# A change to a kernel

A Trainium2 kernel in raw Bass. Each change is traced through the code before it is run; then its result is given, and at the end why.

## The inputs

From the reference program:

~~~python
D_MODEL = 1024
BATCH = 1
SEQ = 512
DEPTH = 1
POOL_WIDTH = D_MODEL // 2
POOL_WINDOWS = (2, 4, 8, 16)
N_POOL_GROUPS = len(POOL_WINDOWS)
POOL_GROUP = POOL_WIDTH // N_POOL_GROUPS
HEAD_DIM = 64
N_HEADS = (D_MODEL // 2) // HEAD_DIM
N_KV = 2
HEADS_PER_KV = N_HEADS // N_KV
Q_WIDTH = N_HEADS * HEAD_DIM
KV_WIDTH = N_KV * HEAD_DIM
CMP_STRIDE = 16
CMP_BLOCK = 2 * CMP_STRIDE
CMP_HIDDEN = 4 * HEAD_DIM
SLC_BLOCK = 64
N_SELECT = 16
WINDOW = 512
Q_BLOCK = SLC_BLOCK
ALIBI_MAX = 8.0
MIX_SIZES = (POOL_WIDTH, Q_WIDTH, KV_WIDTH, KV_WIDTH, KV_WIDTH, KV_WIDTH, KV_WIDTH, KV_WIDTH, 3 * N_HEADS, 2 * D_MODEL)
MIX_IN = sum(MIX_SIZES)
V_SLOTS = (3, 5, 7)
D_FF = 2816
ALPHA = (2.0 * DEPTH) ** 0.25
BETA = (8.0 * DEPTH) ** -0.25
LN_EPS = 1e-5
NEG = -1e30
FORCE = 1e9
kernel_name = 'hybrid_pool_nsa_macaron_block'
~~~

The reference program's inputs, by name, type and shape:

~~~text
x: float32 [1, 512, 1024]
c: float32 [1, 1024]
ln_in_g: float32 [1024]
ln_in_b: float32 [1024]
w_ada: float32 [1, 1024, 9216]
b_ada: float32 [1, 9216]
ffn1_w_in: float32 [1, 1024, 5632]
ffn1_w_out: float32 [1, 2816, 1024]
ln1_g: float32 [1, 1024]
ln1_b: float32 [1, 1024]
w_mix_in: float32 [1, 1024, 3864]
pool_w: float32 [1, 4, 128, 128]
pool_scale: float32 [1, 512]
cmp_pos_k: float32 [1, 32, 64]
cmp_k_w1: float32 [1, 2048, 256]
cmp_k_w2: float32 [1, 256, 64]
cmp_pos_v: float32 [1, 32, 64]
cmp_v_w1: float32 [1, 2048, 256]
cmp_v_w2: float32 [1, 256, 64]
w_branch_a: float32 [1, 512, 1024]
w_branch_b: float32 [1, 512, 1024]
w_mix_out: float32 [1, 1024, 1024]
ln2_g: float32 [1, 1024]
ln2_b: float32 [1, 1024]
ffn2_w_in: float32 [1, 1024, 5632]
ffn2_w_out: float32 [1, 2816, 1024]
ln3_g: float32 [1, 1024]
ln3_b: float32 [1, 1024]
~~~

## The kernel

This version passes the check below. Parts that the changes do not touch are left out, as marked.

~~~python
import math
from contextlib import ExitStack
import numpy as np
import concourse.bass as bass
from concourse import mybir
F32 = mybir.dt.float32
F32R = mybir.dt.float32r
ALU = mybir.AluOpType
ACT = mybir.ActivationFunctionType
AX = mybir.AxisListType
P = 128
D = 1024
T = 512
KT = D // P
TT = T // P
F = 2816
FT = F // P
HEADS, HEAD = 8, 64
GROUPS = 2
HPG = HEADS // GROUPS
STRIDE = 16
N_CMP = T // STRIDE - 1
# ... lines 23 to 27 left out
NEG = -1e30
EPS = 1e-5
ALPHA = 2.0 ** 0.25
# ... lines 31 to 44 left out
C_BADA, C_LNG, C_LNB, C_PSCALE, C_C = 0, 72, 104, 136, 140
N_COLS = 148
LNS = 4
P_OFF = [0, 128, 384, 768]
P_LEN = 1280
# ... lines 50 to 56 stand in the diff
O_HHI = O_X + 4 * KT * T
O_HLO = O_HHI + 4 * KT * T
O_RAW = O_HLO + 4 * KT * T
# ... lines 60 to 62 left out
O_ACC = O_ADARAW + 3 * 2048
O_SCR = O_ACC + 3 * 4096
O_REGION = O_SCR + 4 * 2048
O_CONST = O_REGION + 2 * FT * 4 * T
# ... lines 67 to 73 stand in the diff
            return nc.alloc_sbuf_tensor_at(name, shape, dt, offset=offset)
        ctx.enter_context(nc.sbuf_tensor("whole", [P, 53200], F32))
        X = at("X", [P, KT, T], O_X)
        h_hi = at("h_hi", [P, KT, T], O_HHI, F32R)
        h_lo = at("h_lo", [P, KT, T], O_HLO, F32R)
# ... lines 79 to 81 left out
        ada_raw = at("ada_raw", [P, 3, 512], O_ADARAW)
        acc = at("acc", [P, 3, 1024], O_ACC)
        scr = at("scr", [P, 4, T], O_SCR)
# ... lines 85 to 91 stand in the diff
        V = at("V", [P, 2, TT, P], R + 12288)
        vT = at("vT", [P, 2, T], R + 16384)
        w1v = at("w1v", [P, PAIRS, 256], R)
# ... lines 95 to 119 left out
        ident = at("ident", [P, P], o)
        ones = at("ones", [P, P], o + 512)
        VC = at("VC", [P, P], o + 1024)
        colv = at("colv", [P, N_COLS], o + 1536)
        ada = at("ada", [P, 72], o + 2144)
        mod = at("mod", [P, 6, 8], o + 2432)
        cact = at("cact", [P, 8], o + 2624)
# ... lines 127 to 131 left out
        colp = at("colp", [P, 24], o + 4480)
        assert o + 4576 <= 229344
        psum = ctx.enter_context(nc.psum_tensor("psum", [P, 8, T], F32))
        def bank(n, w=T):
            return psum[:, n, 0:w]
        def sem(name):
            return ctx.enter_context(nc.semaphore(name))
        raw_landed = [sem(f"raw_landed{i}") for i in range(2)]
        ada_landed = [sem(f"ada_landed{i}") for i in range(3)]
        ada0_landed = [sem(f"ada0_landed{i}") for i in range(KT)]
# ... lines 142 to 147 left out
        split_done = sem("split_done")
        panels_used = sem("panels_used")
# ... lines 150 to 152 left out
        ada_acc_start = sem("ada_acc_start")
        ada_cols = sem("ada_cols")
        ada_taken = sem("ada_taken")
        dve_chain = sem("dve_chain")
        act_chain = sem("act_chain")
        s_added = sem("s_added")
        q_added = sem("q_added")
        sq_done = sem("sq_done")
        stats_ready = sem("stats_ready")
# ... lines 162 to 168 stand in the diff
        std_done = sem("std_done")
        mod_ready = sem("mod_ready")
        scaled = sem("scaled")
        xhat_done = sem("xhat_done")
        h_made = sem("h_made")
        h_hi_done = sem("h_hi_done")
        h_split = sem("h_split")
        x_scaled = sem("x_scaled")
        z_done = sem("z_done")
        tanh_done = sem("tanh_done")
        gated = sem("gated")
        hidden_made = sem("hidden_made")
        act_hi_done = sem("act_hi_done")
        act_split = sem("act_split")
        kv_blocks = sem("kv_blocks")
        act_evac = sem("act_evac")
# ... lines 185 to 225 left out
        N_ADA = {1: 6, "mix": 6, 2: 2}
# ... lines 227 to 236 left out
        def _(sp):
            def panel(p, src, width=1024, slot=None):
                need(sp, split_done, p - 1)
                sp.dma_start(raw[:, slot, 0:width], src).then_inc(raw_landed[slot], 16)
            def ada_unit(phase, step, q):
                u = ADA_BASE[phase] + N_ADA[phase] * step + q
                need(sp, ada_used, u - (2 if N_ADA[phase] == 6 else 1))
                col = (ADA_CHUNK[phase] + q // 2) * 1024 + (q % 2) * 512
                sp.dma_start(ada_raw[:, q % 3, :], ada_w[step, :, col:col + 512]).then_inc(
# ... lines 246 to 264 stand in the diff
                    step(it, False)
                ob = base + IN_PANELS
                with sp.Fori(0, 2) as it:
                    for m4 in range(4):
                        off = 0
                        for j, kn in enumerate(OUT_SPLIT):
                            i = 3 * m4 + j
                            panel(ob + 12 * it + i,
                                  ffn_out[n - 1, 4 * it + m4, :, off * P:(off + kn) * P],
                                  width=kn * P, slot=i % 2)
                            off += kn
# ... lines 276 to 285 stand in the diff
                p = B_MIX + i
                if name == "poolw":
                    panel(p, pool_w[:, :], width=512, slot=p % 2)
                else:
                    panel(p, mix_w[k8, :, :], slot=p % 2)
# ... lines 291 to 298 left out
            for i in range(3 * KT):
                branch_panel(i + 2)
                for q in range(2 * (i % 3), 2 * (i % 3) + 2):
                    ada_unit("mix", i // 3, q)
            for m in range(KT):
# ... lines 304 to 311 stand in the diff
        def _(gp):
            gp.memset(ones[:, :], 1.0).then_inc(memset_done, 1)
            def split(p, slot):
                gp.wait_ge(split_hi, p + 1)
                gp.tensor_tensor(w_lo[:, slot, :], raw[:, slot % 2, :], w_hi[:, slot, :].bitcast(F32),
                                 ALU.subtract).then_inc(split_done, 1)
            def splits(start, end):
# ... lines 319 to 321 left out
                with gp.Fori(head, tail) as it:
                    for slot in range(4):
                        split(4 * it + slot, slot)
                for p in range(4 * tail, end):
# ... lines 326 to 342 stand in the diff
                ws = slice(kk * P, (kk + 1) * P)
                pe.matmul(o_, w_hi[:, wslot, ws], xh, start=first, stop=False)
                pe.matmul(o_, w_hi[:, wslot, ws], xl, start=False, stop=False)
                return pe.matmul(o_, w_lo[:, wslot, ws], xh, start=False, stop=last)
            def panel_over_h(p, wslot, b, h_wait=None):
                pe.wait_ge(split_done, p + 1)
                for k in range(KT):
                    if h_wait is not None:
# ... lines 351 to 364 stand in the diff
                    for t in range(TT):
                        ins = pe.transpose(psum[:, 6 + i, t * P:(t + 1) * P],
                                           scr[:, i, t * P:(t + 1) * P], ident[:, :])
                    ins.then_inc(stats_ready, 1)
                for i in range(2):
                    pe.wait_ge(rows_made, 2 * L + i + 1)
# ... lines 371 to 403 stand in the diff
                                k += 1
                            ins.then_inc(panels_used, 1)
                out_tiles(0)
                out_tiles(1)
                pe.wait_ge(ada_taken, ada0 + N_ADA[n] // 2)
                norm_stats(1 if n == 1 else 3)
# ... lines 410 to 426 stand in the diff
                n = MIX8.index(name)
                b = n % 2
                if n in (2, 3):
                    pe.wait_ge(kv_blocks, 4 * (n - 1))
                if n > 3:
                    pe.wait_ge(act_evac, n - 3)
                p = pidx[name]
                panel_over_h(p, p % 4, b, h_wait)
# ... lines 435 to 464 left out
            pe.wait_ge(act_evac, MIX8.index("gate") - 1)
# ... lines 466 to 471 left out
            pe.wait_ge(act_evac, MIX8.index("q3") - 1)
# ... lines 473 to 561 left out
            for m in range(KT):
# ... lines 563 to 574 left out
                pe.wait_ge(split_done, p + 1)
# ... lines 576 to 579 left out
                for k in range(4):
                    ins = product(bank(b + 3), p % 4, 4 + k, o_hi[:, k, :], o_lo[:, k, :], k == 0, k == 3)
                ins.then_inc(panels_used, 1)
            pe.wait_ge(br_mixed, KT)
            pe.wait_ge(ada_used, ADA_BASE["mix"] + 8 * N_ADA["mix"])
# ... lines 585 to 591 stand in the diff
                for k in range(KT):
                    if m == 0:
                        pe.wait_ge(br_split, k + 1)
# ... lines 595 to 601 stand in the diff
        def _(act):
            chain = [0]
            def link(ins):
                chain[0] += 1
                ins.then_inc(act_chain, 1)
                act.wait_ge(act_chain, chain[0])
            def split(p, slot, filled):
                act.wait_ge(raw_landed[slot % 2], 16 * filled)
                need(act, panels_used, p - 3)
                act.activation(w_hi[:, slot, :], raw[:, slot % 2, :], ACT.Copy).then_inc(split_hi, 1)
            todo = [0]
            def split_before(used):
                while todo[0] < min(used + 3, N_PANELS):
                    p = todo[0]
                    split(p, p % 4, p // 2 + 1)
                    todo[0] += 1
            def wait_used(used):
                split_before(used)
                act.wait_ge(panels_used, used)
            def square(L, m):
# ... lines 622 to 624 left out
                else:
                    act.wait_ge(z_done, 8 * (L - 1) + m + 1)
                if m >= 2:
                    act.wait_ge(q_added, 7 * L + max(m - 2, 1))
                act.activation(scr[:, 2 + m % 2, :], X[:, m, :], ACT.Square).then_inc(sq_done, 1)
# ... lines 630 to 671 stand in the diff
                act.wait_ge(hidden_made, cb + FT)
                act.activation(act_hi[:, FT - 1, :], scr[:, (FT - 1) % 2, :], ACT.Copy).then_inc(act_hi_done, 1)
            act.dma_start(colv[:, :], cols[:, :]).then_inc(cols_landed, 16)
            act.dma_start(ident[:, :], ident_in[:, :]).then_inc(const_landed, 16)
# ... lines 676 to 679 left out
            act.activation(cact[:, :], colv[:, C_C:C_C + 8], ACT.Tanh, scale=0.5).then_inc(c_tanh, 1)
# ... lines 681 to 689 left out
            act.wait_ge(panels_used, B_MIX)
# ... lines 691 to 696 left out
            def taken(name):
                return B_MIX + MIX.index(name) + 1
            def k8_bank(name):
                return MIX8.index(name) % 2
            for g in range(4):
                wait_used(taken(f"u{g}"))
# ... lines 703 to 706 left out
                act.activation(pads[:, g % 2, 16:528], bank(k8_bank(f"u{g}")), ACT.Copy).then_inc(act_evac, 1)
                if g >= 1:
                    act.wait_ge(pool_delta, g + 1)
                    act.activation(pool_hi[:, g - 1, :], pads[:, 2 + (g - 1) % 2, 16:528],
# ... lines 711 to 724 stand in the diff
                wait_used(taken(f"q{j}"))
                act.activation(qT[:, j, :], bank(k8_bank(f"q{j}")), ACT.Copy, scale=HEAD ** -0.5).then_inc(act_evac, 1)
            act.wait_ge(cmp_shifted, 1)
            act.activation(Pc[:, :, :, 0:N_CMP], Pc[:, :, :, 0:N_CMP], ACT.Exp).then_inc(cmp_exp, 1)
            for br, name in enumerate(("kslc", "kwin")):
                wait_used(taken(name))
                act.activation(kT[:, br, :], bank(k8_bank(name)), ACT.Copy).then_inc(act_evac, 1)
            for g in range(4):
                act.wait_ge(pool_mixed, g + 1) if g < 3 else wait_used(taken("poolw"))
                act.activation(pool_hi[:, g, :], bank(4 + g % 2), ACT.Copy,
                               scale=colv[:, C_PSCALE + g:C_PSCALE + g + 1]).then_inc(poolout_hi, 1)
            for v, name in enumerate(("vslc", "vwin")):
                wait_used(taken(name))
                act.activation(vT[:, v, :], bank(k8_bank(name)), ACT.Copy).then_inc(act_evac, 1)
# ... lines 739 to 745 left out
            def take_turned(u):
                if u >= 2:
                    act.wait_ge(o_made, u - 1)
                for gi in (0, 2):
# ... lines 750 to 752 left out
                    act.activation(PT[:, u % 2, off:off + w], bank(PT_BANK[gi], w), ACT.Copy).then_inc(turned_act, 1)
            def take_head(h):
                j, g = h % HPG, h // HPG
                act.wait_ge(o_made, 2 * h + 2)
                act.activation(o_hi[64 * g:64 * g + 64, j, :], psum[64 * g:64 * g + 64, 6 + h % 2, :],
                               ACT.Copy).then_inc(o_hi_done, 1)
# ... lines 759 to 766 left out
            for m in range(KT):
                b = 4 * (m % 2)
                for q in range(2):
# ... lines 770 to 772 left out
                    act.activation(tab[:, m % 2, q, :], bank(b + q), ACT.Tanh, scale=0.5).then_inc(br_tanh, 1)
                act.wait_ge(br_mixed, m + 1)
                act.activation(mixed_hi[:, m, :], tab[:, m % 2, 0, :], ACT.Copy).then_inc(br_hi, 1)
# ... lines 776 to 787 left out
        def _(dve):
            chain = [0]
            def link(ins):
                chain[0] += 1
                ins.then_inc(dve_chain, 1)
                dve.wait_ge(dve_chain, chain[0])
# ... lines 794 to 806 left out
            def squares(L, m):
# ... lines 808 to 813 left out
                dve.tensor_tensor(scr[:, 1, :], a, scr[:, 2 + m % 2, :], ALU.add).then_inc(q_added, 1)
            def modulation(b, chunk):
# ... lines 816 to 819 left out
                dve.tensor_tensor(ada[:, 8 * chunk:8 * chunk + 8], colp[:, 0:8],
                                  colv[:, C_BADA + 8 * chunk:C_BADA + 8 * chunk + 8],
                                  ALU.add).then_inc(ada_taken, 1)
            def norm_columns(L):
                g = colv[:, C_LNG + 8 * L:C_LNG + 8 * L + 8]
                b = colv[:, C_LNB + 8 * L:C_LNB + 8 * L + 8]
                if L < 3:
                    sh = ada[:, 24 * L:24 * L + 8]
                    sc = ada[:, 24 * L + 8:24 * L + 16]
                    link(dve.tensor_scalar(mod[:, 5, :], sc, 1.0, None, ALU.add))
                    dve.tensor_tensor(mod[:, 0, :], mod[:, 5, :], g, ALU.mult)
                    link(dve.tensor_tensor(mod[:, 1, :], mod[:, 5, :], b, ALU.mult))
                    dve.tensor_scalar(mod[:, 2, :], g, ALPHA, None, ALU.mult)
                    dve.tensor_scalar(mod[:, 3, :], b, ALPHA, None, ALU.mult)
                    dve.tensor_tensor(mod[:, 1, :], mod[:, 1, :], sh, ALU.add).then_inc(mod_ready, 1)
                else:
                    dve.tensor_scalar(mod[:, 2, :], g, 1.0, None, ALU.mult)
                    dve.tensor_scalar(mod[:, 3, :], b, 1.0, None, ALU.mult).then_inc(mod_ready, 1)
            def norm(L):
# ... lines 839 to 848 left out
                dve.tensor_scalar(st[:, 3, :], st[:, 3, :], 0.0, EPS, ALU.max, ALU.add).then_inc(var_done, 1)
# ... lines 850 to 856 left out
                for i, row in enumerate((5, 7)):
                    if i:
                        dve.wait_ge(stats_small, L + 1)
                    dve.tensor_tensor(scr[:, i, :].rearrange("p (t c) -> p t c", c=P),
                                      ident[:, :].rearrange("p (o c) -> p o c", o=1).broadcast_to([P, TT, P]),
# ... lines 862 to 876 stand in the diff
                dve.wait_ge(ada_landed[q % 3], 16 * ada_slot_count(phase, step, q))
                a = acc[:, q // 2, (q % 2) * 512:(q % 2) * 512 + 512]
                if isinstance(step, int):
                    sc = cact[:, step:step + 1]
                else:
                    sc = cact[:, bass.ds(step, 1)]
                if isinstance(step, int) and step == 0:
                    dve.tensor_scalar(a, ada_raw[:, q % 3, :], sc, None, ALU.mult).then_inc(ada_used, 1)
                else:
                    dve.wait_ge(ada_used, u - N_ADA[phase] + 1)
                    dve.scalar_tensor_tensor(a, ada_raw[:, q % 3, :], sc, a, ALU.mult, ALU.add).then_inc(ada_used, 1)
            def feed_forward(n):
                base, cb = in_base(n), chunk_base(n)
                def lo(c, b):
                    dve.wait_ge(act_hi_done, cb + c + 1)
                    if isinstance(c, int):
                        hi, lo_ = act_hi[:, c, :], act_lo[:, c, :]
                    else:
# ... lines 895 to 917 stand in the diff
                    chunk(it, 0, False)
                    chunk(it, 1, False)
# ... lines 920 to 926 stand in the diff
                        modulation(6, gate_chunk + m)
                    if m == 0:
                        dve.wait_ge(ada_taken, cols0 + 1)
                        link(dve.tensor_scalar(mod[:, 4, :], ada[:, 8 * gate_chunk:8 * gate_chunk + 8], factor,
                                               None, ALU.mult))
                    if m == 3:
                        dve.wait_ge(ada_taken, cols0 + chunks)
                        dve.wait_ge(x_scaled, 8 * L)
                        norm_columns(L)
                    dve.wait_ge(panels_used, used(m))
                    dve.wait_ge(x_scaled, 8 * (L - 1) + m + 1)
                    dve.scalar_tensor_tensor(X[:, m, :], bank(4 + m % 2), mod[:, 4, m:m + 1], X[:, m, :],
                                             ALU.mult, ALU.add).then_inc(z_done, 1)
                    if m >= 1:
                        squares(L, m - 1)
                    sums(L, m)
                squares(L, KT - 1)
# ... lines 944 to 975 stand in the diff
            norm(1)
            norm_tiles(1)
            def taken(name):
                return B_MIX + MIX.index(name) + 1
            dve.wait_ge(h_split, 16)
# ... lines 981 to 984 left out
            for kv, name in enumerate(("kc", "vc")):
                dve.wait_ge(panels_used, taken(name))
# ... lines 987 to 996 left out
            for g, w in enumerate(WINDOWS):
                dve.wait_ge(act_evac, g + 1)
# ... lines 999 to 1003 left out
                step = 2
# ... lines 1005 to 1014 left out
                dve.tensor_tensor(s[:, 16:32], head, u[:, 16:32], ALU.subtract).then_inc(pool_delta, 1)
                if g >= 1:
                    dve.wait_ge(pool_hi_done, g)
                    dve.tensor_tensor(pool_lo[:, g - 1, :], pads[:, 2 + (g - 1) % 2, 16:528],
                                      pool_hi[:, g - 1, :].bitcast(F32), ALU.subtract).then_inc(pool_split, 1)
            dve.wait_ge(pool_hi_done, 4)
            dve.tensor_tensor(pool_lo[:, 3, :], pads[:, 3, 16:528],
                              pool_hi[:, 3, :].bitcast(F32), ALU.subtract).then_inc(pool_split, 1)
# ... lines 1023 to 1029 left out
            dve.scalar_tensor_tensor(scr[0:CROWS, 0, :], sq, 1.0, hb, ALU.add, ALU.mult).then_inc(cmp_act, 1)
# ... lines 1031 to 1134 left out
            for m in range(KT):
# ... lines 1136 to 1139 left out
                for q in range(2):
                    dve.wait_ge(br_tanh, 2 * m + q + 1)
                    dve.scalar_tensor_tensor(tab[:, m % 2, q, :], tab[:, m % 2, q, :], 1.0, bank(b + 2 + q),
                                             ALU.add, ALU.mult).then_inc(br_gated, 1)
                dve.wait_ge(br_gated, 2 * m + 2)
                dve.tensor_tensor(tab[:, m % 2, 0, :], tab[:, m % 2, 0, :], tab[:, m % 2, 1, :],
                                  ALU.add).then_inc(br_mixed, 1)
# ... lines 1147 to 1155 left out
def _tiles(w):
    K, N = w.shape
    return np.ascontiguousarray(w.reshape(K // P, P, N // P, P).transpose(2, 1, 0, 3)).reshape(N // P, P, K)
def _constants():
# ... lines 1160 to 1163 left out
    end = np.arange(N_CMP) * STRIDE + 2 * STRIDE - 1
    d = t[:, None] - end[None, :]
    slopes = 2.0 ** -np.arange(1.0, HEADS + 1)
    cb = np.where(d[:, None, :] < 0, NEG, -slopes[None, :, None] * d[:, None, :]).astype(np.float32)
    cb = cb.reshape(TT, P, HEADS, N_CMP).transpose(1, 0, 2, 3)
# ... lines 1169 to 1174 left out
def _mixer_columns():
    q0, kv0, g0 = 512, 1024, 1792
    br0 = g0 + 24
    at = {f"u{g}": np.arange(P) + P * g for g in range(4)}
# ... lines 1179 to 1181 left out
        at[n] = np.arange(P) + kv0 + P * i
# ... lines 1183 to 1187 left out
def kernel(**inputs):
# ... lines 1189 to 1193 left out
    arrays = {}
    arrays["xT"] = np.ascontiguousarray(a["x"][0].T.reshape(KT, P, T).transpose(1, 0, 2))
    arrays["cols"] = np.ascontiguousarray(np.concatenate(
        [column(a["b_ada"][0])] + [column(v) for v in (a["ln_in_g"], a["ln1_g"][0], a["ln2_g"][0], a["ln3_g"][0],
# ... lines 1198 to 1205 stand in the diff
    padded = np.concatenate([a["w_mix_in"][0], np.zeros((D, 1), np.float32)], axis=1)
    arrays["mix_w"] = _tiles(padded[:, cols])
    arrays["pool_w"] = np.ascontiguousarray(a["pool_w"][0].transpose(1, 0, 2)).reshape(P, 4 * P)
    heads = np.concatenate([np.concatenate([np.arange(64) + 64 * j, np.arange(64) + 64 * (4 + j)]) for j in range(4)])
    arrays["branch_w"] = np.concatenate([_tiles(a["w_branch_a"][0]), _tiles(a["w_branch_b"][0][heads])], axis=2)
    arrays["mixout_w"] = _tiles(a["w_mix_out"][0])
    arrays["w1"] = np.stack([a[n][0].reshape(PAIRS, P, 256).transpose(1, 0, 2) for n in ("cmp_k_w1", "cmp_v_w1")])
    arrays["w2"] = np.ascontiguousarray(
        np.stack([a[n][0].reshape(HID_T, P, HEAD) for n in ("cmp_k_w2", "cmp_v_w2")]).transpose(2, 0, 1, 3))
    arrays["pos"] = np.ascontiguousarray(
        np.stack([a[n][0].reshape(PAIRS, P).T for n in ("cmp_pos_k", "cmp_pos_v")], axis=1))
    arrays.update(_constants())
    nc = _bacc.Bacc("TRN2", target_bir_lowering=False, num_devices=1)
    ins = {}
    for name in arrays:
# ... lines 1221 to 1227 stand in the diff
    return np.ascontiguousarray(got.reshape(D, T).T).reshape(1, T, D)
~~~

## The check

Each version is built for the chip and then run in the instruction-level simulator with its race detector on. The run must end, and the outputs must be finite and agree with the reference within bounds. A version can fail by a data race, a semaphore race, a deadlock, NaN or inf, wrong values, a read of memory that it has not written, or a refusal by the build. The simulator fills memory that was never written with NaN and refuses most reads of bytes that still belong to an earlier tile.

## Change 1, to the kernel above

~~~diff
--- before.py
+++ after.py
@@ -50,7 +50,10 @@
 PT_OFF = [0, 512, 896, 1152]
 PT_GROUPS = [[0], [1], [2, 3]]
 PT_BANK = [4, 5, 0]
-ADA_DIRECT = 3
+FIRST = 6
+FIRST_PANELS = [[0, 1], [], [2], [], [3], [4], [5], [6]]
+POOL_NORM = 5
+LAST_ORDER = [0, 1, 5, 2, 3, 6, 4, 7]
 UNITS = [(h, br) for h in range(HEADS) for br in range(2)]
 SBUF_BASE = 16512
 O_X = SBUF_BASE
@@ -67,7 +70,7 @@
 def need(eng, sem, value):
     if not isinstance(value, int) or value > 0:
         eng.wait_ge(sem, value)
-def build(nc, xT, cols, ada_w, ffn_in, ffn_out, mix_w, pool_w, branch_w, mixout_w,
+def build(nc, xT, cols, ada_w, ada1, ffn_in, ffn_out, mix_w, pool_w, branch_w, mixout_w,
           w1, w2, pos, ident_in, dist_in, cbias_in, cmask_in, icnt_in, out):
     with ExitStack() as ctx:
         def at(name, shape, offset, dt=F32):
@@ -85,7 +88,8 @@
         hbuf = at("hbuf", [P, KT, T], O_REGION + 20480)
         act_hi = at("act_hi", [P, FT, T], O_REGION, F32R)
         act_lo = at("act_lo", [P, FT, T], O_REGION + FT * 2048, F32R)
-        ada_start = at("ada_start", [P, KT, 2048], O_REGION)
+        ada_first = [at(f"ada_first{k}", [P, KT, 2 * P], O_REGION + (8192 * k if k < 2 else 20480 + 8192 * k))
+                     for k in range(KT)]
         R = O_REGION
         qT = at("qT", [P, 4, T], R)
         kT = at("kT", [P, 2, T], R + 8192)
@@ -162,7 +166,14 @@
         stats_small = sem("stats_small")
         rows_made = sem("rows_made")
         rows_ready = sem("rows_ready")
-        ada_direct = sem("ada_direct")
+        rows_copied = sem("rows_copied")
+        first_step = sem("first_step")
+        first_acc = sem("first_acc")
+        first_cols = sem("first_cols")
+        first_summed = sem("first_summed")
+        first_mod = sem("first_mod")
+        xhat_pool = sem("xhat_pool")
+        pool_scaled = sem("pool_scaled")
         cmp_turned = sem("cmp_turned")
         cmp_hidden_T = sem("cmp_hidden_T")
         var_done = sem("var_done")
@@ -246,19 +257,20 @@
                     ada_landed[q % 3], 16)
             def feed_forward(n):
                 base = in_base(n)
-                def step(it, with_ada, with_panels=True):
+                def step(it, with_ada, started=0):
                     for j in range(4):
                         c = 2 * it + 2 + j // 2
-                        if with_panels:
+                        if j >= started:
                             panel(base + 4 * it + 4 + j, ffn_in[n - 1, c, j % 2, :, :], slot=j % 2)
                         if with_ada:
                             per = N_ADA[n]
                             for q in ([0, 1], [2], [3, 4], [5])[j]:
                                 if q < per:
                                     ada_unit(n, it, q)
-                for j in range(2 if n == 1 else 0, 4):
-                    panel(base + j, ffn_in[n - 1, j // 2, j % 2, :, :], slot=j % 2)
-                step(0, True)
+                if n == 2:
+                    for j in range(4):
+                        panel(base + j, ffn_in[n - 1, j // 2, j % 2, :, :], slot=j % 2)
+                step(0, True, 3 if n == 1 else 0)
                 with sp.Fori(1, KT) as it:
                     step(it, True)
                 with sp.Fori(KT, FT // 2 - 1) as it:
@@ -276,10 +288,10 @@
             for i in range(4):
                 sp.dma_start(X[:, 2 * i:2 * i + 2, :], xT[:, 2 * i:2 * i + 2, :]).then_inc(
                     x_landed[i], 16)
-            for j in range(2):
-                panel(j, ffn_in[0, 0, j, :, :], slot=j)
             for k in range(KT):
-                sp.dma_start(ada_start[:, k, :], ada_w[k, :, 0:2048]).then_inc(ada0_landed[k], 16)
+                for p in FIRST_PANELS[k]:
+                    panel(p, ffn_in[0, p // 2, p % 2, :, :], slot=p % 2)
+                sp.dma_start(ada_first[k][:, :, :], ada1[k, :, :, :]).then_inc(ada0_landed[k], 16)
             feed_forward(1)
             k8 = 0
             for i, name in enumerate(MIX):
@@ -304,8 +316,8 @@
                 p = B_MIXOUT + m
                 panel(p, mixout_w[m, :, :], slot=p % 2)
             feed_forward(2)
-            for m in range(KT):
-                sp.wait_ge(x_scaled, 8 * 3 + m + 1)
+            for i, m in enumerate(LAST_ORDER):
+                sp.wait_ge(x_scaled, 8 * 3 + i + 1)
                 sp.dma_start(out[m, :, :], X[:, m, :]).then_inc(out_stored, 16)
             sp.wait_ge(out_stored, 16 * KT)
         @block.gpsimd
@@ -326,17 +338,24 @@
                     split(p, p % 4)
             start = 0
             for L, end in enumerate((B_FFN1, B_MIX, B_FFN2)):
-                if end:
+                if L:
                     splits(start, end + 3)
-                else:
-                    for p in range(3):
-                        split(p, p)
-                start = end + 3
+                start = end + 3 if L else FIRST + 1
                 for m in range(KT):
+                    if L == 0:
+                        for p in FIRST_PANELS[m]:
+                            split(p, p % 4)
                     gp.wait_ge(h_hi_done, 8 * L + m + 1)
                     gp.tensor_tensor(h_lo[:, m, :], hbuf[:, m, :], h_hi[:, m, :].bitcast(F32),
                                      ALU.subtract).then_inc(h_split, 1)
             splits(start, N_PANELS)
+            gp.wait_ge(z_done, 8 * 3)
+            for m in range(POOL_NORM, KT):
+                gp.wait_ge(rows_copied, 2 * 1 + 1)
+                gp.tensor_tensor(X[:, m, :], X[:, m, :], scr[:, 2, :], ALU.mult).then_inc(pool_scaled, 1)
+                gp.wait_ge(rows_copied, 2 * 1 + 2)
+                gp.wait_ge(pool_scaled, m - POOL_NORM + 1)
+                gp.tensor_tensor(X[:, m, :], X[:, m, :], scr[:, 3, :], ALU.subtract).then_inc(xhat_pool, 1)
         @block.tensor
         def _(pe):
             def product(o_, wslot, kk, xh, xl, first, last):
@@ -351,14 +370,22 @@
                         pe.wait_ge(h_split, h_wait + k + 1)
                     ins = product(bank(b), wslot, k, h_hi[:, k, :], h_lo[:, k, :], k == 0, k == KT - 1)
                 ins.then_inc(panels_used, 1)
-            def turn_modulation(s, b, count, taken=None):
-                if taken is not None:
-                    pe.wait_ge(ada_taken, taken)
+            def turn_modulation(s, b, taken):
+                need(pe, ada_taken, taken)
                 for m in range(8):
                     ins = pe.transpose(psum[:, b + m // 4, (m % 4) * P:(m % 4) * P + P],
                                        acc[:, s, m * P:(m + 1) * P], ident[:, :])
-                if count:
-                    ins.then_inc(ada_cols, 1)
+                ins.then_inc(ada_cols, 1)
+            def turn_first(k):
+                pe.wait_ge(first_acc, 2 * (k + 1))
+                if k == 0:
+                    pe.wait_ge(rows_copied, 2)
+                if k >= 2:
+                    pe.wait_ge(first_summed, k - 1)
+                for q in range(4):
+                    ins = pe.transpose(psum[:, 6 + k % 2, q * P:(q + 1) * P],
+                                       acc[:, k % 2, q * P:(q + 1) * P], ident[:, :])
+                ins.then_inc(first_cols, 1)
             def norm_stats(L):
                 for i, added in enumerate((s_added, q_added)):
                     pe.wait_ge(added, 7 * (L + 1))
@@ -371,33 +398,46 @@
                     pe.matmul(bank(6 + i), ones[:, :], scr[:, i, :], start=True, stop=True).then_inc(rows_ready, 1)
             def feed_forward(n):
                 base, cb = in_base(n), chunk_base(n)
-                def chunk(it, c2, first=False):
+                def chunk(it, c2, b):
                     c = 2 * it + c2
-                    need(pe, hidden_made, cb + c - 1)
+                    need(pe, hidden_made, cb + c - 1 if b == 2 * c2 else 0)
                     for gu in range(2):
-                        panel_over_h(base + 2 * c + gu, 2 * c2 + gu, 2 * c2 + gu,
-                                     (0 if n == 1 else 16) if first and gu == 0 else None)
-                chunk(0, 0, True)
-                chunk(0, 1)
-                with pe.Fori(1, FT // 2) as it:
-                    chunk(it, 0)
-                    chunk(it, 1)
+                        panel_over_h(base + 2 * c + gu, 2 * c2 + gu, b + gu)
+                h0 = 0 if n == 1 else 16
+                if n == 1:
+                    turn_first(0)
+                for i in range(FIRST * KT):
+                    k, m = divmod(i, FIRST)
+                    if m == 0:
+                        if n == 1 and k + 1 < KT:
+                            turn_first(k + 1)
+                        pe.wait_ge(h_split, h0 + k + 1)
+                    if i % 8 == 0:
+                        pe.wait_ge(split_done, base + i // 8 + 1)
+                    ins = product(bank(m), (i // 8) % 4, i % 8, h_hi[:, k, :], h_lo[:, k, :], k == 0, k == KT - 1)
+                    if i % 8 == 7:
+                        ins.then_inc(panels_used, 1)
+                chunk(1, 1, 6)
+                with pe.Fori(2, FT // 2) as it:
+                    chunk(it, 0, 0)
+                    chunk(it, 1, 2)
                 ob = base + IN_PANELS
                 pe.wait_ge(ada_used, ADA_BASE[n] + 8 * N_ADA[n])
-                pe.wait_ge(act_split, cb + FT)
                 zb = 0 if n == 1 else 16
-                ada0 = 1 if n == 1 else 7
+                ada0 = 0 if n == 1 else 6
                 def out_tiles(it):
                     for m4 in range(4):
                         m = 4 * it + m4
                         if it == 0 and m4 < N_ADA[n] // 2:
-                            turn_modulation(m4, 6, True, ada0 + m4)
+                            turn_modulation(m4, 6, ada0 + m4)
                         if not isinstance(it, int) or m >= 2:
                             pe.wait_ge(z_done, zb + m - 1)
                         k = 0
                         for j, kn in enumerate(OUT_SPLIT):
                             i = 3 * m4 + j
                             pe.wait_ge(split_done, ob + 12 * it + i + 1)
+                            if it == 0 and m4 == 0:
+                                pe.wait_ge(act_split, cb + k + kn)
                             for kk in range(kn):
                                 ins = product(bank(4 + m4 % 2), i % 4, kk, act_hi[:, k, :],
                                               act_lo[:, k, :], k == 0, k == FT - 1)
@@ -410,17 +450,6 @@
             pe.wait_ge(memset_done, 1)
             pe.wait_ge(const_landed, 16 * 4)
             norm_stats(0)
-            for k in range(ADA_DIRECT):
-                pe.wait_ge(ada0_landed[k], 16)
-            pe.wait_ge(ada_acc_start, 1)
-            for c in range(16):
-                for k in range(ADA_DIRECT):
-                    ins = pe.matmul(psum[:, 5, c:c + 1], ada_start[:, k, c * P:(c + 1) * P], cact[:, k:k + 1],
-                                    start=(k == 0), stop=(k == ADA_DIRECT - 1))
-            ins.then_inc(ada_direct, 1)
-            pe.wait_ge(ada_acc_start, KT - ADA_DIRECT + 1)
-            turn_modulation(0, 0, False)
-            turn_modulation(1, 2, True)
             feed_forward(1)
             pidx = {name: B_MIX + i for i, name in enumerate(MIX)}
             def k8_panel(name, h_wait=None):
@@ -585,7 +614,7 @@
             for m in range(KT):
                 p = B_MIXOUT + m
                 if m < 3:
-                    turn_modulation(m, 6, True, 4 + m)
+                    turn_modulation(m, 6, 3 + m)
                 if m >= 2:
                     pe.wait_ge(z_done, 8 + m - 1)
                 pe.wait_ge(split_done, p + 1)
@@ -595,7 +624,7 @@
                     ins = product(bank(4 + m % 2), p % 4, k, mixed_hi[:, k, :], mixed_lo[:, k, :],
                                   k == 0, k == KT - 1)
                 ins.then_inc(panels_used, 1)
-            pe.wait_ge(ada_taken, 7)
+            pe.wait_ge(ada_taken, 6)
             norm_stats(2)
             feed_forward(2)
         @block.scalar
@@ -630,42 +659,66 @@
             def norm(L):
                 act.wait_ge(var_done, L + 1)
                 act.activation(st[:, 4, :], st[:, 3, :], ACT.Sqrt).then_inc(std_done, 1)
-                if L == 0:
-                    split_before(0)
-                act.wait_ge(mod_ready, L + 1)
+                if L in (0, 3):
+                    for i in range(2):
+                        act.wait_ge(rows_ready, 2 * L + i + 1)
+                        act.activation(scr[:, 2 + i, :], bank(6 + i), ACT.Copy).then_inc(rows_copied, 1)
+                if L:
+                    act.wait_ge(mod_ready, L + 1)
                 if L < 3:
                     def make_h(m):
                         act.wait_ge(xhat_done, 8 * L + m + 1)
+                        if L == 0:
+                            act.wait_ge(first_mod, m + 1)
                         act.activation(hbuf[:, m, :], X[:, m, :], ACT.Identity,
                                        bias=mod[:, 1, m:m + 1], scale=mod[:, 0, m:m + 1]).then_inc(h_made, 1)
-                    make_h(0)
+                    if L:
+                        make_h(0)
                     for m in range(KT):
-                        if m + 1 < KT:
+                        if L == 0:
+                            for p in FIRST_PANELS[m]:
+                                split(p, p % 4, p // 2 + 1)
+                                todo[0] += 1
+                            make_h(m)
+                        elif m + 1 < KT:
                             make_h(m + 1)
                         act.wait_ge(h_made, 8 * L + m + 1)
                         act.activation(h_hi[:, m, :], hbuf[:, m, :], ACT.Copy).then_inc(h_hi_done, 1)
-                for m in range(KT):
-                    act.wait_ge(xhat_done, 8 * L + m + 1)
+                if L == 0:
+                    act.wait_ge(mod_ready, 1)
+                for m in range(KT) if L < 3 else LAST_ORDER:
+                    if L == 3 and m >= POOL_NORM:
+                        act.wait_ge(xhat_pool, m - POOL_NORM + 1)
+                    else:
+                        act.wait_ge(xhat_done, 8 * L + m + 1)
                     act.activation(X[:, m, :], X[:, m, :], ACT.Identity,
                                    bias=mod[:, 3, m:m + 1], scale=mod[:, 2, m:m + 1]).then_inc(x_scaled, 1)
             def feed_forward(n):
                 base, cb = in_base(n), chunk_base(n)
-                def chunk(it, c2):
+                def chunk(it, c2, b=None):
                     c = 2 * it + c2
                     if not (isinstance(c, int) and c == 0):
                         act.wait_ge(hidden_made, cb + c)
                         act.activation(act_hi[:, c - 1, :] if isinstance(c, int) else
                                        act_hi[:, bass.ds(c - 1, 1), :].rearrange("p o t -> p (o t)"),
                                        scr[:, 1 - c2, :], ACT.Copy).then_inc(act_hi_done, 1)
-                    split(base + 2 * c + 3, (2 * c2 + 3) % 4, base // 2 + c + 2)
-                    act.wait_ge(panels_used, base + 2 * c + 1)
+                    if b is None:
+                        split(base + 2 * c + 3, (2 * c2 + 3) % 4, base // 2 + c + 2)
+                        act.wait_ge(panels_used, base + 2 * c + 1)
                     need(act, act_split, cb + c - 1)
-                    act.activation(scr[:, c2, :], bank(2 * c2), ACT.Tanh, scale=0.5).then_inc(tanh_done, 1)
-                    split(base + 2 * c + 4, 2 * c2, base // 2 + c + 3)
-                assert todo[0] == base + 3
-                chunk(0, 0)
-                chunk(0, 1)
-                with act.Fori(1, FT // 2) as it:
+                    act.activation(scr[:, c2, :], bank(2 * c2 if b is None else b), ACT.Tanh,
+                                   scale=0.5).then_inc(tanh_done, 1)
+                    if b is None:
+                        split(base + 2 * c + 4, 2 * c2, base // 2 + c + 3)
+                wait_used(base + FIRST)
+                for c in range(FIRST // 2):
+                    chunk(c // 2, c % 2, 2 * c)
+                p = base + 9
+                split(p, p % 4, p // 2 + 1)
+                act.wait_ge(panels_used, base + 7)
+                chunk(1, 1, 6)
+                split(p + 1, (p + 1) % 4, (p + 1) // 2 + 1)
+                with act.Fori(2, FT // 2) as it:
                     chunk(it, 0)
                     chunk(it, 1)
                 todo[0] = base + IN_PANELS + 3
@@ -711,14 +764,14 @@
                                    ACT.Copy).then_inc(pool_hi_done, 1)
             act.wait_ge(pool_delta, 5)
             act.activation(pool_hi[:, 3, :], pads[:, 3, 16:528], ACT.Copy).then_inc(pool_hi_done, 1)
-            wait_used(taken("gate"))
-            act.activation(vT[:, 0, :], bank(k8_bank("gate")), ACT.Tanh, scale=0.5).then_inc(act_evac, 1)
             act.wait_ge(cmp_hidden, 1)
             hb = psum[0:CROWS, 2, :]
             sq = scr[0:CROWS, 1, :]
             act.activation(sq, hb, ACT.Square).then_inc(cmp_sq, 1)
             act.wait_ge(cmp_arg, 1)
             act.activation(sq, sq, ACT.Tanh, scale=GELU_A).then_inc(cmp_tanh, 1)
+            wait_used(taken("gate"))
+            act.activation(vT[:, 0, :], bank(k8_bank("gate")), ACT.Tanh, scale=0.5).then_inc(act_evac, 1)
             wait_used(taken("q0"))
             act.activation(qT[:, 0, :], bank(k8_bank("q0")), ACT.Copy, scale=HEAD ** -0.5).then_inc(act_evac, 1)
             for j in range(1, 4):
@@ -862,15 +915,23 @@
                                       st[:, row, :].rearrange("p (t o) -> p t o", o=1).broadcast_to([P, TT, P]),
                                       ALU.mult).then_inc(rows_made, 1)
             def normalize_tile(L, m):
-                if m < KT:
-                    dve.wait_ge(rows_ready, 2 * L + 1)
-                    dve.tensor_tensor(X[:, m, :], X[:, m, :], bank(6), ALU.mult).then_inc(scaled, 1)
+                if m < (POOL_NORM if L == 3 else KT):
+                    if L:
+                        dve.wait_ge(rows_ready, 2 * L + 1)
+                    else:
+                        dve.wait_ge(rows_copied, 1)
+                    dve.tensor_tensor(X[:, m, :], X[:, m, :], bank(6) if L else scr[:, 2, :],
+                                      ALU.mult).then_inc(scaled, 1)
                 if m >= 1:
-                    dve.wait_ge(rows_ready, 2 * L + 2)
+                    if L:
+                        dve.wait_ge(rows_ready, 2 * L + 2)
+                    else:
+                        dve.wait_ge(rows_copied, 2)
                     dve.wait_ge(scaled, 8 * L + m)
-                    dve.tensor_tensor(X[:, m - 1, :], X[:, m - 1, :], bank(7), ALU.subtract).then_inc(xhat_done, 1)
+                    dve.tensor_tensor(X[:, m - 1, :], X[:, m - 1, :], bank(7) if L else scr[:, 3, :],
+                                      ALU.subtract).then_inc(xhat_done, 1)
             def norm_tiles(L):
-                for m in range(KT + 1):
+                for m in range((POOL_NORM if L == 3 else KT) + 1):
                     normalize_tile(L, m)
             def ada_unit(phase, step, q):
                 u = ADA_BASE[phase] + N_ADA[phase] * step + q
@@ -895,23 +956,24 @@
                         hi = act_hi[:, bass.ds(c, 1), :].rearrange("p o t -> p (o t)")
                         lo_ = act_lo[:, bass.ds(c, 1), :].rearrange("p o t -> p (o t)")
                     dve.tensor_tensor(lo_, scr[:, b, :], hi.bitcast(F32), ALU.subtract).then_inc(act_split, 1)
-                def chunk(it, c2, with_ada):
+                def chunk(it, c2, with_ada, b=None):
                     c = 2 * it + c2
                     if not (isinstance(c, int) and c == 0):
                         lo(c - 1, 1 - c2)
                     dve.wait_ge(tanh_done, cb + c + 1)
-                    dve.scalar_tensor_tensor(scr[:, c2, :], scr[:, c2, :], 1.0, bank(2 * c2),
+                    b0 = 2 * c2 if b is None else b
+                    dve.scalar_tensor_tensor(scr[:, c2, :], scr[:, c2, :], 1.0, bank(b0),
                                              ALU.add, ALU.mult).then_inc(gated, 1)
                     if with_ada:
                         per = N_ADA[n] // 2
                         for q in range(per * c2, per * c2 + per):
                             ada_unit(n, it, q)
                     dve.wait_ge(gated, cb + c + 1)
-                    dve.wait_ge(panels_used, base + 2 * c + 2)
-                    dve.tensor_tensor(scr[:, c2, :], scr[:, c2, :], bank(2 * c2 + 1), ALU.mult).then_inc(hidden_made, 1)
-                chunk(0, 0, True)
-                chunk(0, 1, True)
-                with dve.Fori(1, KT) as it:
+                    dve.wait_ge(panels_used, base + (FIRST if b is not None and b < FIRST else 2 * c + 2))
+                    dve.tensor_tensor(scr[:, c2, :], scr[:, c2, :], bank(b0 + 1), ALU.mult).then_inc(hidden_made, 1)
+                for c in range(4):
+                    chunk(c // 2, c % 2, True, 2 * c)
+                with dve.Fori(2, KT) as it:
                     chunk(it, 0, True)
                     chunk(it, 1, True)
                 with dve.Fori(KT, FT // 2) as it:
@@ -920,7 +982,7 @@
                 lo(FT - 1, (FT - 1) % 2)
             def residual(L, gate_chunk, factor, used):
                 chunks = 1 if L == 3 else 3
-                cols0 = {1: 1, 2: 4, 3: 7}[L]
+                cols0 = {1: 0, 2: 3, 3: 6}[L]
                 for m in range(KT):
                     if m < chunks:
                         dve.wait_ge(ada_cols, cols0 + m + 1)
@@ -944,32 +1006,44 @@
             dve.wait_ge(c_tanh, 1)
             link(dve.scalar_tensor_tensor(cact[:, :], cact[:, :], 1.0, colv[:, C_C:C_C + 8], ALU.add, ALU.mult))
             dve.tensor_scalar(cact[:, :], cact[:, :], 0.5, None, ALU.mult).then_inc(ada_acc_start, 1)
-            a01 = acc[:, 0:2, :].rearrange("p s c -> p (s c)")
             for m in range(KT):
                 sums(0, m)
                 if m >= 1:
                     squares(0, m)
+            g0, b0 = colv[:, C_LNG:C_LNG + 8], colv[:, C_LNB:C_LNB + 8]
+            dve.tensor_scalar(mod[:, 2, :], g0, ALPHA, None, ALU.mult)
+            dve.tensor_scalar(mod[:, 3, :], b0, ALPHA, None, ALU.mult).then_inc(mod_ready, 1)
+            def first_sums(k):
+                dve.wait_ge(ada0_landed[k], 16)
+                if k >= 2:
+                    dve.wait_ge(first_cols, k - 1)
+                for r in range(KT):
+                    a = acc[:, k % 2, (r % 2) * 2 * P:(r % 2) * 2 * P + 2 * P]
+                    w = ada_first[k][:, r, :]
+                    if r < 2:
+                        ins = dve.tensor_scalar(a, w, cact[:, r:r + 1], None, ALU.mult)
+                    else:
+                        dve.wait_ge(first_step, (KT - 2) * k + r - 1)
+                        ins = dve.scalar_tensor_tensor(a, w, cact[:, r:r + 1], a, ALU.mult, ALU.add)
+                    ins.then_inc(first_step if r < KT - 2 else first_acc, 1)
+            def first_columns(k):
+                dve.wait_ge(first_cols, k + 1)
+                link(dve.tensor_reduce(colp[:, 0:2], bank(6 + k % 2).rearrange("p (a s c) -> p s a c", a=2, s=2),
+                                       AX.XY, ALU.add).then_inc(first_summed, 1))
+                link(dve.tensor_tensor(ada[:, k:16:8], colp[:, 0:2], colv[:, C_BADA + k:C_BADA + 16:8], ALU.add))
+                link(dve.tensor_scalar(mod[:, 5, k:k + 1], ada[:, 8 + k:9 + k], 1.0, None, ALU.add))
+                dve.tensor_tensor(mod[:, 0, k:k + 1], mod[:, 5, k:k + 1], g0[:, k:k + 1], ALU.mult)
+                dve.scalar_tensor_tensor(mod[:, 1, k:k + 1], b0[:, k:k + 1], mod[:, 5, k:k + 1], ada[:, k:k + 1],
+                                         ALU.mult, ALU.add).then_inc(first_mod, 1)
+            first_sums(0)
             norm(0)
+            first_sums(1)
+            normalize_tile(0, 0)
             for k in range(KT):
-                normalize_tile(0, k)
-                if k >= ADA_DIRECT:
-                    dve.wait_ge(ada0_landed[k], 16)
-                    dve.wait_ge(ada_acc_start, k - ADA_DIRECT + 1)
-                    if k == ADA_DIRECT:
-                        ins = dve.tensor_scalar(a01, ada_start[:, k, :], cact[:, k:k + 1], None, ALU.mult)
-                    else:
-                        ins = dve.scalar_tensor_tensor(a01, ada_start[:, k, :], cact[:, k:k + 1], a01,
-                                                       ALU.mult, ALU.add)
-                    ins.then_inc(ada_acc_start, 1)
-            normalize_tile(0, KT)
-            dve.wait_ge(ada_direct, 1)
-            link(dve.tensor_tensor(ada[:, 0:16], psum[:, 5, 0:16], colv[:, C_BADA:C_BADA + 16], ALU.add))
-            dve.wait_ge(ada_cols, 1)
-            link(dve.tensor_reduce(colp[:, 0:16], psum[:, 0:4, :].rearrange("p b (m c) -> p (b m) c", c=P),
-                                   AX.X, ALU.add))
-            dve.tensor_tensor(ada[:, 0:16], ada[:, 0:16], colp[:, 0:16], ALU.add).then_inc(ada_taken, 1)
-            dve.wait_ge(ada_taken, 1)
-            norm_columns(0)
+                normalize_tile(0, k + 1)
+                if k + 2 < KT:
+                    first_sums(k + 2)
+                first_columns(k)
             feed_forward(1)
             ob1 = B_FFN1 + IN_PANELS
             residual(1, 2, 0.25, lambda m: ob1 + 3 * m + 3)
@@ -1198,8 +1272,11 @@
                                                       a["ln_in_b"], a["ln1_b"][0], a["ln2_b"][0], a["ln3_b"][0])]
         + [column(a["pool_scale"][0]), column(a["c"][0])], axis=1))
     arrays["ada_w"] = np.ascontiguousarray(a["w_ada"][0]).reshape(KT, P, 9 * D)
+    arrays["ada1"] = a["w_ada"][0][:, :2 * D].reshape(KT, P, 2, KT, P).transpose(3, 1, 0, 2, 4).reshape(KT, P, KT, 2 * P)
     def ffn_in(w):
-        return np.stack([_tiles(w[:, :F]), _tiles(w[:, F:])], axis=1)
+        panels = np.stack([_tiles(w[:, :F]), _tiles(w[:, F:])], axis=1).reshape(2 * FT, P, KT, P)
+        first = panels[:FIRST].transpose(2, 0, 1, 3).reshape(FIRST, KT, P, P).transpose(0, 2, 1, 3)
+        return np.concatenate([first, panels[FIRST:]]).reshape(FT, 2, P, D)
     arrays["ffn_in"] = np.stack([ffn_in(a["ffn1_w_in"][0]), ffn_in(a["ffn2_w_in"][0])])
     arrays["ffn_out"] = np.stack([_tiles(a["ffn1_w_out"][0]), _tiles(a["ffn2_w_out"][0])])
     cols = _mixer_columns()
@@ -1221,7 +1298,7 @@
         arrays[name] = np.ascontiguousarray(arrays[name])
         ins[name] = nc.dram_tensor(f"in_{name}", arrays[name].shape, F32, kind="ExternalInput").ap()
     out = nc.dram_tensor("out_0", (KT, P, T), F32, kind="ExternalOutput").ap()
-    build(nc, *[ins[n] for n in ("xT", "cols", "ada_w", "ffn_in", "ffn_out", "mix_w", "pool_w", "branch_w",
+    build(nc, *[ins[n] for n in ("xT", "cols", "ada_w", "ada1", "ffn_in", "ffn_out", "mix_w", "pool_w", "branch_w",
                                  "mixout_w", "w1", "w2", "pos", "ident", "dist", "cbias", "cmask", "icnt")], out)
     r = _run(nc, [{f"in_{n}": v for n, v in arrays.items()}], core_ids=[0])
     got = r.results[0]["out_0"]
~~~

### Trace

1. The hunks, in order.
 - Constants: `ADA_DIRECT` goes; `FIRST = 6`, `FIRST_PANELS`, `POOL_NORM = 5`, `LAST_ORDER` come.
 - `ada_first[k]`: eight [P, 8, 256] tiles in the region, replacing `ada_start`.
 - Semaphores: `ada_direct` goes, eight are added.
 - SP: panels 0 to 6 interleave with `ada_first` loads; the last stores follow `LAST_ORDER`.
 - Pool: split order in norm 0; tiles 5 to 7 of norm 3.
 - PE: `turn_first`, a k-major first 48 products over banks 0 to 5, chunk 3 in banks 6 and 7.
 - ACT: row copies into scr 2 and 3, `make_h` per column, bank arguments, the gate tanh moved later.
 - DVE: `first_sums`, `first_columns`, `normalize_tile` from scr, `ada_taken` counts lowered by one.
 - Host: `ada1` and the permuted `ffn_in`.

2. Space. `ada_first` offsets are 0 and 8192, then 20480+8192k: k=2 at 36864, k=7 at 77824, ending 86016. `hbuf` occupies 20480 to 36864 (8·512·4 = 16384). No overlap. The region is 2·22·2048 = 90112 bytes, so the tiles fit. `act_hi` reuses 0 to 45056: chunk 0's write follows `hidden_made`, which follows all eight h splits and hence all `first_sums`. The `hbuf` readers end before the first product group does. This closes.

3. Host layout. `ada1` after reshape (k', p, s, m, c), transpose(3,1,0,2,4) gives (m, p, k', s, c), then [m, P, k', 256]. `ada_first[k][:, r, :]` is row block r, columns s·128+c of output tile k. This matches `cact[:, r]`. In `ffn_in`, `panels[:6]` is (j, p, k, c); transpose(2,0,1,3) gives (k, j, p, c), flattened order i = 6k+j. Reshape (6, 8, P, P) and transpose(0,2,1,3) gives panel i//8, partition, slot i%8. PE uses k, m = divmod(i, 6), weight (i//8), i%8, bank m. Bank m holds panel j=m, so gate/up pairs sit at 2c, 2c+1. It matches.

4. Weight availability. i=0..47 spans 6 panels. k=0 uses i 0 to 5 (panel 0), k=1 i 6 to 11 (panels 0, 1), k=2 to 17 (panel 2), k=3 to 23, k=4 24 to 29 (panel 3), k=5 30 to 35 (panels 3, 4), k=6 36 to 41 (4, 5), k=7 42 to 47 (5). `FIRST_PANELS` gives ACT splits: before m=0 panels 0,1; m=2 panel 2; m=4 panel 3; 5: 4; 6: 5; 7: 6. Slot reuse: `need(act, panels_used, p - 3)`: panel 4 needs panels_used 1, which PE gives at i=7, k=1. It needs h_split 2, already enabled by earlier ACT work. Panel 5 before make_h(6) needs 2 used (i=15, k=2). Panel 6 needs 3 (i=23, k=3). All are earlier k. Pool splits panel p before h_lo m, in the same order as ACT. At k=4, PE needs panel 3, whose split precedes h m=4. No cycle.

5. SP panels: `need(sp, split_done, p - 1)`. Panel 2 needs split_done 1; Panel 3 needs 2; panel 4 needs 3, where split 2 happens on ACT before make_h(2). SP then issues ada_first[5] after panel 4. make_h(2) needs first_mod 3, hence ada_first[0..4], issued before. Panel 3 sits at k=4 and needs only panels 0, 1. Panel 5 at k=6 needs split_done 4, panel 3 on Pool after h_lo 3, first_mod 4. Panel 6 at k=7 needs split 4, after h_lo 4. No loop. `step(0, True, 3)` skips j=0..2 (panels 4, 5, 6), begins with 7 and still issues ada units. Ada slots' unit 0 runs at DVE chunk 0, so ada_used waits for units beyond 2 wait for DVE. SP order: ada 0,1 then 2, then 3 (needs ada_used 1), 4, then panel 7, then 5. DVE chunk 0 takes q 0 to 2 after tanh 1, needing only the first six panels. ACT does `wait_used(base + 6)`, which runs `split_before(6)`: todo is 7 here, up to 9, so splits panels 7 and 8 first. Panel 8 comes from step(1), after ada unit 5, which needs ada_used 4. ada_used 4 needs DVE chunk 1, which needs tanh of chunk 1, on ACT after the split of panel 8.

6. That suspicion needs the unit order in full. For n=1, step(it=0): j=0: ada 0,1; j=1: ada 2; j=2: ada 3 and 4; j=3: panel 7, ada 5. `need(sp, ada_used, u - (2 if N_ADA[phase] == 6 else 1))`: unit 3 needs 1, unit 4 needs 2, unit 5 needs 3. ACT would have to split 7 before tanh 0. Panel 7 sits behind ada unit 3 (needs ada_used ≥ 1), and ada_used 1 is DVE's `ada_unit(1, 0, 0)`, issued after `dve.wait_ge(tanh_done, cb + 0 + 1)`. Tanh 0 on ACT comes after `wait_used(base + FIRST)`.

7. `split_before(6)`: `while todo[0] < min(used + 3, N_PANELS)` with used = base + 6 = 6 (B_FFN1 as base 0, per `panel(j, ...)` starting at 0). todo after the norm loop is 7, since seven `todo[0] += 1`. The bound is 9, so ACT issues `split(7, 3, 4)`: `act.wait_ge(raw_landed[1], 16 * 4)`. Panels 1, 3, 5, 7 land in slot 1; the fourth is panel 7. So ACT waits for panel 7's load.8. On SP, `step(0, True, 3)` issues ada units 0, 1, 2 freely (u-2 ≤ 0 is dropped by `need`). At j=2 it reaches unit 3 with `need(sp, ada_used, 1)`, before the j=3 panel 7. ADA_BASE[1] is on an omitted line, but PE's `pe.wait_ge(ada_used, ADA_BASE[n] + 8 * N_ADA[n])` with only 48 phase-1 increments printed before it is consistent with 0. The cycle is then: SP holds panel 7 for `ada_used` 1; DVE gives that in `chunk(0, 0, True, 0)` only after `tanh_done` 1; ACT gives tanh 0 only after `split(7)`; `split(7)` waits for panel 7. SP's waits are in its own program order, so no timing breaks it. In the old version the first tanh followed only `split(base + 3)`, and panel 6 and earlier stood ahead of unit 3, so this arrangement did not arise.

9. Phase 2, for comparison: `N_ADA[2]` is 2, units are issued only at j=0, and unit u needs u-1. Unit 1 of step 0 needs only all earlier phases used; panel 7 is not held, and panel 8 precedes step 1's units. Only the first feed-forward is caught.

10. Remaining places, briefly. `turn_first(0)` waits `rows_copied` 2 before overwriting bank 6, so ACT's copies finish first; `turn_first(k)` waits `first_summed` k-1 before reusing a bank. `first_sums(k)` waits `first_cols` k-1 before reusing acc. The step counter (8-2)k + r - 1 gives 1 at k=0, r=2, and in-order increments make the r-2 product complete. PE groups open in banks 0 to 5 are one per bank, so `first_mm` clearing of a whole bank, as the Trainium skill's PSUM page states, does not reach another group. Pool's norm-3 multiplies and subtracts use SBUF scr 2 and 3, not PSUM, which is legal for it, and `rows_copied` 3 and 4 order them after ACT's copies.

11. Weighing: the layouts, banks and row copies close. The wait ring in steps 7 and 8 is met on every schedule, at the first feed-forward, before any output. The forecast is a hang: SP at ada unit 3, ACT at the split of panel 7, DVE at the first tanh, and PE and Pool stopping behind them.

Verdict before the run: it deadlocks (chance of passing: 6 in 100).

### Result

The version was refused by the build.

~~~text
AssertionError: I-6063: 2 semaphore updates (first_summed, dve_chain) on one instruction; bass accepts 1. The compiler would reject dve_chain. Put dve_chain on a later instruction.
  line 840, in build: @block.vector
  line 1046, in _: first_columns(k)
  line 1031, in first_columns: link(dve.tensor_reduce(colp[:, 0:2], bank(6 + k % 2).rearrange("p (a s c) -> p s a c", a=2, s=2),
  line 845, in link: ins.then_inc(dve_chain, 1)
~~~

## Trying a fix

The message names two updates on one instruction, `first_summed` and `dve_chain`, where one is accepted. In `first_columns` the `tensor_reduce` already carries `.then_inc(first_summed, 1)`, and the `link` round it adds `dve_chain`. The change wrote both. PE needs the first count before it reuses a bank, and DVE needs the reduce complete before it reads `colp`. Waiting for `first_summed` at `k + 1` serves both, without the chain. No other printed `link` argument carries an increment.

The refusal hides the ring of steps 7 and 8: `wait_used(base + FIRST)` splits panels 7 and 8 before the first tanh, while panel 7 stands behind ada unit 3, likely numbered from 0. So ACT splits only through `base + 6` beforehand, and takes 7 and 8 after the three tanhs.

~~~diff
--- before.py
+++ after.py
@@ -711,7 +711,9 @@
                     if b is None:
                         split(base + 2 * c + 4, 2 * c2, base // 2 + c + 3)
-                wait_used(base + FIRST)
+                split_before(base + 4)
+                act.wait_ge(panels_used, base + FIRST)
                 for c in range(FIRST // 2):
                     chunk(c // 2, c % 2, 2 * c)
+                split_before(base + 6)
                 p = base + 9
                 split(p, p % 4, p // 2 + 1)
@@ -1029,6 +1031,7 @@
             def first_columns(k):
                 dve.wait_ge(first_cols, k + 1)
-                link(dve.tensor_reduce(colp[:, 0:2], bank(6 + k % 2).rearrange("p (a s c) -> p s a c", a=2, s=2),
-                                       AX.XY, ALU.add).then_inc(first_summed, 1))
+                dve.tensor_reduce(colp[:, 0:2], bank(6 + k % 2).rearrange("p (a s c) -> p s a c", a=2, s=2),
+                                  AX.XY, ALU.add).then_inc(first_summed, 1)
+                dve.wait_ge(first_summed, k + 1)
                 link(dve.tensor_tensor(ada[:, k:16:8], colp[:, 0:2], colv[:, C_BADA + k:C_BADA + 16:8], ALU.add))
                 link(dve.tensor_scalar(mod[:, 5, k:k + 1], ada[:, 8 + k:9 + k], 1.0, None, ALU.add))
~~~

The reduce keeps one update, and its count reaches 1 to 8 in step with `k + 1`. Panels 7 and 8 are split after tanh 2, before DVE chunk 2 must finish: its unit 8 stands behind panel 9, which needs split 7 only. In the second feed-forward panels 3 to 6 are still split first. The risks are the stepped column slices, not yet built, and the gate tanh now behind `cmp_hidden`, whose PE order is left out. A pass is slightly likelier than not. Chance of passing: 56 in 100.

The patched version failed with a data race.

~~~text
PsumBankConflict: PSUM bank conflict (core 0): Activation READ(psum) and the earlier DVE READ(psum) both use PSUM bank 6, partitions 0-31, and nothing orders them: the earlier instruction is DVE instruction #951 and engine Activation is only synchronized with DVE instructions through #948. Two engines may not access one 2048-byte PSUM bank within the same 32-partition quadrant at the same time, reads included and whether or not their bytes overlap (here partitions 0-127 on DVE and 0-127 on Activation): the bank is one single-ported RAM per partition and the hardware does not arbitrate. On trn2 the NEFF runs to completion and NRT reports TRAINIUM_NC_ERROR_TYPE_PSUM_COLLISION (NRT_EXEC_COMPLETED_WITH_ERR, code 1004), a colliding read can return corrupted data and a colliding Activation or DVE write is mostly dropped; measured for every pairing of a PE write, an Activation read or write and a DVE read or write in one block, clean across quadrants and across banks. Order the two with a semaphore wait, or put them on different banks. (neuron-cc's scheduler fences such pairs, in a pass con
~~~

### A second try, on top of the first

The first try holds as far as the run went: the build accepts the kernel and no hang is reported. Another fault now shows. Activation and DVE both read bank 6 unordered; ACT is ordered only through DVE #948, and the DVE read is #951. In norm 0 `normalize_tile` reads scr, so the pair is likely norm 3: `rows_ready` 7 releases both the new ACT copy of `bank(6)` and the DVE multiply by `bank(6)`. Bank 7 has the same pair at `rows_ready` 8. The change set this off by giving `L in (0, 3)` the copies but switching DVE to scr only when L is 0. One reader per bank cures it: DVE in norm 3 reads scr 2 and 3 too, after `rows_copied` 3 and 4, as Pool does.

~~~diff
--- before.py
+++ after.py
@@ -919,17 +919,17 @@
             def normalize_tile(L, m):
                 if m < (POOL_NORM if L == 3 else KT):
-                    if L:
+                    if L in (1, 2):
                         dve.wait_ge(rows_ready, 2 * L + 1)
                     else:
-                        dve.wait_ge(rows_copied, 1)
-                    dve.tensor_tensor(X[:, m, :], X[:, m, :], bank(6) if L else scr[:, 2, :],
+                        dve.wait_ge(rows_copied, 2 * (L // 3) + 1)
+                    dve.tensor_tensor(X[:, m, :], X[:, m, :], bank(6) if L in (1, 2) else scr[:, 2, :],
                                       ALU.mult).then_inc(scaled, 1)
                 if m >= 1:
-                    if L:
+                    if L in (1, 2):
                         dve.wait_ge(rows_ready, 2 * L + 2)
                     else:
-                        dve.wait_ge(rows_copied, 2)
+                        dve.wait_ge(rows_copied, 2 * (L // 3) + 2)
                     dve.wait_ge(scaled, 8 * L + m)
-                    dve.tensor_tensor(X[:, m - 1, :], X[:, m - 1, :], bank(7) if L else scr[:, 3, :],
+                    dve.tensor_tensor(X[:, m - 1, :], X[:, m - 1, :], bank(7) if L in (1, 2) else scr[:, 3, :],
                                       ALU.subtract).then_inc(xhat_done, 1)
             def norm_tiles(L):
~~~

`2 * (L // 3)` gives counts 1 and 2 in norm 0, 3 and 4 in norm 3. ACT is then the only reader of the broadcast rows in banks 6 and 7 there, and DVE and Pool only read scr 2 and 3 afterwards. The copies wait for nothing from those DVE reads, so no ring arises. The conflict stands near the end of the program, so little should remain hidden; wrong values are the residual risk. Chance of passing: 86 in 100.

The patched version passed the check.

The run confirms the three repairs together; the patched version was not run on a chip. The split-order hunk was never run alone, and its ring rests on `ADA_BASE[1]`, a left-out value taken as 0; panel 7 also stands behind unit 4. The last patch cures the bank conflict. It gives up DVE's direct bank reads in norm 3, so DVE now waits for ACT's copies; Pool keeps tiles 5 to 7.

## Why change 1 failed

The builder accepts one semaphore update on a compute instruction such as this reduce, as the first message states. The earlier version's printed `link` calls pass bare instructions, so each carries the helper's update alone. A wait must still stand between the reduce and the read of `colp[:, 0:2]`: the Trainium skill's VectorE page says that program order and the DRAIN do not make a same-engine read after write safe.

The second fault has its own rule. The Trainium skill's PSUM page forbids two engines in one bank and quadrant at once, reads against reads included. Before the change ACT copied no rows out of the banks in norm 3, so DVE was the only reader of the broadcast rows once PE had made them. The new copies and DVE's reads hung on the same PE semaphore, with nothing between the two readers. A wait on the copies orders them, and reading SBUF leaves ACT alone in those banks.

The trace in hindsight. No step looked at how many increments `first_columns` attaches. Step 10 used `first_summed` only as a guard for bank reuse and passed over the `link` round the reduce. It also ordered Pool's norm-3 reads after ACT's copies without asking who else reads those banks, so step 11's claim that the banks and row copies close is wrong: DVE still read those banks in norm 3.

The ring of steps 7 and 8 was never run, because the build stopped first. On the printed lines it is likely real, with `base` and `ADA_BASE[1]` taken as 0. The patched version does not have it: ACT takes panels 7 and 8 after the tanhs of chunks 0 to 2, so `ada_used` can rise first.

Counts to correct: unit 5 needs `ada_used` 3, not step 5's 4. Panel 7 stands behind unit 4 as well, so it needs `ada_used` 2, not only step 8's 1. In step 4, `k` = 2 uses panels 1 and 2, not panel 2 alone, since `i` 12 to 15 lie in panel 1; panel 1 is split before `h_lo` 0, so that order still closes.

To carry over. Count the semaphore updates on each new or altered compute instruction, those that a helper adds included: the message shows that the builder accepts one. When a change adds an access to a PSUM bank from another engine, list every access to that bank, and order those of different engines that share a 32-partition quadrant, reads against reads included.
